# A change to a kernel

A Trainium2 kernel in raw Bass. Each change is traced through the code before it is run; then its result is given, and at the end why.

## The inputs

From the reference program:

~~~python
D_MODEL = 1024
BATCH = 1
SEQ = 512
DEPTH = 2
DEC_BATCH = 1
DEC_SEQ = 32
PAST_LEN = 1024
CHUNK = 64
KEY_BLOCK = 16
N_AB = (DEPTH + 1) // 2
N_C = DEPTH // 2
D_A = D_MODEL
P_A = 64
H_A = D_A // P_A
N_A = 128
G_A = 2
CONV_K = 4
CONV_DIM_A = D_A + 2 * G_A * N_A
H_B = 4
DK_B = D_MODEL // 2 // H_B
DV_B = D_MODEL // H_B
GLA_LOWRANK = 16
GLA_GATE_NORM = 16.0
HGRN_EXPAND = 128
H_C = D_MODEL // HGRN_EXPAND
DK_C = HGRN_EXPAND
DV_C = D_MODEL // H_C
D_C = H_C * DK_C
D_FF = 2816
EPS = 1e-6
TINY = 1e-30
IN_AB = D_A + CONV_DIM_A + H_A + 2 * H_B * DK_B + 2 * H_B * DV_B + GLA_LOWRANK
IN_C = 2 * D_C + 2 * H_C * DV_C
F32 = jnp.float32
kernel_name = 'hybrid_ssd_gla_hgrn2_macaron_stream'
~~~

The reference program's inputs, by name, type and shape:

~~~text
x_prompt: float32 [1, 512, 1024]
x_sample: float32 [1, 32, 1024]
state_ssm: float32 [1, 1, 16, 64, 128]
state_conv: float32 [1, 1, 3, 1536]
state_gla: float32 [1, 1, 4, 128, 256]
state_hgrn: float32 [1, 1, 8, 128, 128]
norm_ffn1: float32 [2, 1024]
ffn1_w_gu: float32 [2, 1024, 5632]
ffn1_w_down: float32 [2, 2816, 1024]
norm_mix: float32 [2, 1024]
ab_w_in: float32 [1, 1024, 5664]
ssm_conv_w: float32 [1, 4, 1536]
ssm_conv_b: float32 [1, 1536]
ssm_dt_bias: float32 [1, 16]
ssm_a_log: float32 [1, 16]
ssm_d: float32 [1, 16]
ssm_norm_w: float32 [1, 1024]
gla_w_gk: float32 [1, 16, 512]
gla_b_gk: float32 [1, 512]
gla_norm_w: float32 [1, 256]
ab_w_out: float32 [1, 2048, 1024]
c_w_in: float32 [1, 1024, 4096]
hgrn_lb_logits: float32 [1, 1024]
hgrn_norm_w: float32 [1, 128]
c_w_out: float32 [1, 1024, 1024]
norm_ffn2: float32 [2, 1024]
ffn2_w_gu: float32 [2, 1024, 5632]
ffn2_w_down: float32 [2, 2816, 1024]
norm_final: float32 [1024]
~~~

## The kernel

This version passes the check below. Parts that the changes do not touch are left out, as marked.

~~~python
from contextlib import ExitStack
import concourse.bass as bass
from concourse import mybir
F = mybir.dt.float32
FR = mybir.dt.float32r
I32 = mybir.dt.int32
ALU = mybir.AluOpType
ACT = mybir.ActivationFunctionType
ds = bass.ds
P = 128
D = 1024
KT = D // P
TP, TS = 512, 32
T = TP + TS
HT = T // 2
FRONT = 288
REST = T - FRONT
CH = 128
NC = TP // CH
TPAD = TP + CH
FF = 2816
FT = FF // P
GROUPS = [(0, 8), (8, 6), (14, 8)]
PLAIN = 4
PAIRS = FT - PLAIN
# ... lines 26 to 31 left out
CREDIT = 4
# ... lines 33 to 37 left out
NV = 143
# ... lines 39 to 45 left out
def dense_plan():
# ... lines 47 to 50 left out
    def ffn(tag):
        phase(f"{tag}_up", 2 * PLAIN, KT)
        for g, (_, nf) in enumerate(GROUPS):
            phase(f"{tag}_down{g}", KT, nf)
# ... lines 55 to 72 left out
def build(nc, a, o):
    phases, unit_rows = dense_plan()
    plan = {name: (u, n, k) for name, u, n, k in phases}
    with ExitStack() as ctx:
        def sem(name):
            return ctx.enter_context(nc.semaphore(name))
        def at(name, shape, offset, dt=F):
            return nc.alloc_sbuf_tensor_at(name, [P] + list(shape), dt, offset=offset)
# ... lines 81 to 91 left out
        V = at("V", [2, 4, 4 * P], w[0])
# ... lines 93 to 97 left out
        HSS = at("HSS", [D], w[0])
# ... lines 99 to 104 left out
        vec = place("vec", [NV], w)
        cst = place("cst", [36], w)
# ... lines 107 to 110 left out
        nvec = place("nvec", [48], w)
        free = w[0]
        w = [free]
# ... lines 114 to 120 left out
        w = [free]
        AB = place("AB", [2, 8, T], w, FR)
        AH, AL = AB[:, 0], AB[:, 1]
        late = w[0] + 2 * 7 * 4 * P * 4 - 9 * HT * 4
        WH, WL, WS = {}, {}, {}
        for b in (1, 0):
# ... lines 127 to 132 stand in the diff
        TG = place("TG", [2, T], w)
        AV = place("AV", [T], w)
        UR = place("UR", [HT], w)
        RT = place("RT", [T], w)
        US = place("US", [2, HT], w)
        YRS = place("YRS", [NC + 1], w)
# ... lines 139 to 145 stand in the diff
        w = [free]
        DTG = place("DTG", [T], w)
        WGK = place("WGK", [512], w)
# ... lines 149 to 152 left out
        DTK = at("DTK", [7, NC + 1, HA], yh_at)
        ROWS = at("ROWS", [T], yh_at + T * 4)
        SQY = at("SQY", [2, T], yh_at + 4 * T * 4)
        yl_at = yh_at + KT * T * 4
        Y = at("Y", [KT, T], yl_at)
        BC = place("BC", [4, T], w)
        XX = place("XX", [2, T], w)
# ... lines 160 to 165 left out
        HIO = at("HIO", [KT, P], h0_at)
# ... lines 167 to 207 left out
        ON = place("ON", [KT, T], w)
        GG = place("GG", [2, T], w)
        GOB = at("GOB", [2, KT, T], GM["xl_at"], FR)
        GOH, GOL = GOB[:, 0], GOB[:, 1]
        assert GM["qw_at"] == GM["xl_at"] + KT * T * 4
        w = [free]
# ... lines 214 to 216 left out
        PD = ctx.enter_context(nc.psum_tensor("PD", [P, 4, 512], F))
        PM = ctx.enter_context(nc.psum_tensor("PM", [P, 4, 512], F))
        cum_rows = nc.dram_tensor("cum_rows", (HA, T), F, kind="Internal").ap()
# ... lines 220 to 225 left out
        def bank(s, which):
            if s % 2 == 0:
                return {"sum": PM[:, 0, 0:HT], "front": PM[:, 2, 0:HT], "rear": PM[:, 3, 0:HT]}[which]
            b = 2 * (1 - plan[FFNS[s // PAIRS][0] + "_down0"][0] % 2)
            return {"sum": PM[:, 1, 0:HT], "front": PD[:, b, 0:HT], "rear": PD[:, b + 1, 0:HT]}[which]
        def groups(f):
            out = []
            for g, (f0, nf) in enumerate(GROUPS):
                out.append((g, nf, [PAIRS * f + t - PLAIN for t in range(f0, f0 + nf) if t >= PLAIN]))
            return out
# ... lines 236 to 242 stand in the diff
        def part_at(s, part):
            order = ("plain", "diff", "sum") if first_two(s) else ("diff", "plain", "sum")
            return 3 * s + order.index(part) + 1
        def slot_of(s):
            t = PLAIN + s % PAIRS
            return t - max(f0 for f0, _ in GROUPS if f0 <= t)
        product_at = {}
        for f in range(len(FFNS)):
            for _, _, ss in groups(f):
                turns = [(ss[0], p) for p in (1, 5, 6, 2, 7)]
                for s in ss:
# ... lines 254 to 260 stand in the diff
            return s - 1 if s % PAIRS >= 2 else s - s % PAIRS
        def two(x):
            return x.rearrange("p (s t) -> p s t", s=2)
        def tile(x, m):
            return x[:, ds(m, 1), :].rearrange("p a t -> p (a t)")
        names = """hi_ready lo_ready unit_done pair_read consts_made early_psum early_vec x_psum h_ready
# ... lines 267 to 274 left out
            pair_high pair_low pair_sums product_done pair_copied c22_made parts_high parts_made""".split()
        S = {n: sem(n) for n in names}
        raw_landed = [sem(f"raw_landed{s}") for s in range(4)]
        x_landed = [sem(f"x_landed{s}") for s in range(5)]
        pair_landed = [sem(f"pair_landed{b}") for b in range(2)]
        y_stored = sem("y_stored")
        passed = {e: sem(f"waits_passed_{e}") for e in ("sp", "pe")}
        engines = {"sp": nc.sync, "act": nc.scalar, "dve": nc.vector, "pe": nc.tensor, "pool": nc.gpsimd}
# ... lines 283 to 289 left out
        def loop(e, lo, hi, body):
# ... lines 291 to 297 left out
        def _(sp):
# ... lines 299 to 309 left out
            def first_loads():
                xp = a["x_prompt"].rearrange("b (c t) d -> t (b c) d", t=CH)
                gu = a["ffn1_w_gu"][0].rearrange("(k p) n -> p k n", p=P)
                def part(q):
                    sp.dma_start(xin[:, 0:NC, 2 * P * q:2 * P * q + 2 * P], xp[:, :, 2 * P * q:2 * P * q + 2 * P]).then_inc(x_landed[q], 16)
                def weight(b):
                    c = (b % 2) * FF + b // 2 * P
                    load(b, b, gu[:, :, c:c + P], KT).then_inc(raw_landed[b], 16)
# ... lines 318 to 334 left out
                weight(2)
                weight(3)
            def ffn(f, gu, down, start=0):
# ... lines 338 to 363 stand in the diff
            wy = a["ab_w_out"][0][0:D, :].rearrange("(k p) n -> p k n", p=P)
            wo = a["ab_w_out"][0][D:2 * D, :].rearrange("(k p) n -> p k n", p=P)
            cin = a["c_w_in"][0].rearrange("(k p) n -> p k n", p=P)
            cout = a["c_w_out"][0].rearrange("(k p) n -> p k n", p=P)
            first_loads()
            ffn(0, a["ffn1_w_gu"][0], a["ffn1_w_down"][0], 1)
# ... lines 370 to 415 left out
            for n, (dst, src) in enumerate(((o["ssm_p"], HIO), (o["ssm_s"], HSIO))):
                sp.wait_ge(S["hout_copied"], n + 1)
                for e in range(2):
                    sp.dma_start(dst.rearrange(ssm, e=2)[e * PA:(e + 1) * PA], src[e * PA:(e + 1) * PA, :, :]).then_inc(S["hout_stored"], 16)
# ... lines 420 to 439 left out
            for k, c in enumerate((0, 1, 2, NC)):
                sp.wait_ge(S["y_scaled"], k + 1)
                dst = o["y_p"][0, c * CH:(c + 1) * CH, :] if c < NC else o["y_s"][0]
                sp.dma_start(dst, yout[0:CH if c < NC else TS, c, :]).then_inc(y_stored, 16)
# ... lines 444 to 447 left out
        def _(pool):
            pool.sem_inc(S["lo_ready"], CREDIT)
# ... lines 450 to 488 left out
            pool.wait_ge(S["unit_done"], plan["ab_heads"][0] + CREDIT)
# ... lines 490 to 494 left out
        def _(act):
# ... lines 496 to 498 left out
            def hi(ps, i, k):
                hold("act", raw_landed[ps % 4], 16 * i + 16 * (ps // 4 + 1))
                if ps == plan["ab_small"][0]:
                    act.wait_ge(S["lowrank_landed"], 16)
                hold("act", S["unit_done"], 4 * i + (ps - 1 + CREDIT))
                A(whi[ps % 2][:, 0:k, :], raw[ps % 4][:, 0:k, :], ACT.Copy).then_inc(S["hi_ready"], 1)
            def run(name, evac, begun=False):
# ... lines 506 to 516 left out
                for b in range(min(4, n)):
                    ahead = u0 + 4 * i + b + 2
                    if ahead < len(unit_rows):
                        hi(ahead, 0, unit_rows[ahead])
                    evac(i, b)
            def x_high(e, m, turn, final=False):
                hold("act", S["h_ready"], turn + (e * KT + 1))
                if not final:
                    A(tile(XH, m), tile(H, m), ACT.Copy, scale=vec[:, ds(m + NORM_COL[e], 1)]).then_inc(S["xh_ready"], 1)
# ... lines 526 to 528 left out
            def x_out(e, m, turn, final=False):
                x_high(e, m, turn, final)
                x_square(e, m, turn)
            def rms(e, name=None):
# ... lines 533 to 536 left out
                if name:
                    hi(plan[name][0] + 2, 0, KT)
                act.wait_ge(S["ms_ready"], e)
                A(two(LR[:, :]), PM[:, 0:2, 0:HT], ACT.Ln, scale=1.0 / D, bias=eps[:, 0:1])
                act.drain()
                A(RS[:, :], LR[:, :], ACT.Exp, scale=-0.5).then_inc(S["rs_ready"], 1)
            def plain_hi(s):
                b = s % 2
# ... lines 545 to 551 stand in the diff
                A(WH[b][:, 3:5, :], WS[b][:, 0:2, :], ACT.Copy).then_inc(S["pair_high"], 1)
            def sum_hi(s):
                b = s % 2
                act.wait_ge(S["pair_sums"], 2 * s + 2)
                A(WH[b][:, 5:7, :], WS[b][:, 2:4, :], ACT.Copy).then_inc(S["pair_high"], 1)
            def p1_copy(s):
                act.wait_ge(S["product_done"], product_at[s, 1])
                if s >= 2:
                    act.wait_ge(S["act_made"], hidden_of(s - 2) + 1)
                A(bank(s, "sum"), bank(s, "front"), ACT.Copy).then_inc(S["pair_copied"], 1)
            def u2_copy(s):
                act.wait_ge(S["product_done"], product_at[s, 6])
                if s:
                    act.wait_ge(S["gate_scaled"], hidden_of(s - 1) + 1)
                A(US[:, 0, :], bank(s, "sum"), ACT.Copy).then_inc(S["pair_copied"], 1)
            def u3_copy(s):
                act.wait_ge(S["product_done"], product_at[s, 7])
                if s:
                    act.wait_ge(S["c22_made"], s)
                A(US[:, 1, :], bank(s, "sum"), ACT.Copy).then_inc(S["pair_copied"], 1)
# ... lines 572 to 577 left out
            def t_first(f, r):
                c = NORM_COL[FFNS[f][1]]
                act.wait_ge(S["parts_made"], 13 * f + 3 * r + 1)
                A(TF[:, 0, :], DH[:, :], ACT.Copy, scale=vec[:, c + r:c + r + 1])
                A(XN[:, :], H[:, r + 4, HT:T], ACT.Copy, scale=nvec[:, c + r + 4:c + r + 5])
                act.drain().then_inc(S["parts_high"], 1)
            def t_highs(f, r):
                act.wait_ge(S["parts_made"], 13 * f + 3 * r + 2)
                A(XT[:, 0, r, :, :], TF[:, :, :], ACT.Copy).then_inc(S["parts_high"], 1)
            def t3_highs(f):
                u0 = plan[FFNS[f][0] + "_up"][0]
                act.wait_ge(S["unit_done"], u0 + 2 * PLAIN + CREDIT)
# ... lines 590 to 596 stand in the diff
                silu_set()
                for b in range(n):
                    if 0 < b < n - 2:
# ... lines 600 to 623 stand in the diff
                        u3_copy(s)
                        if s > s0:
                            act_hi(hidden_of(s - 1), slot_of(s - 1))
                        if s < last:
                            p1_copy(s + 1)
# ... lines 629 to 639 stand in the diff
                    closing = g == len(GROUPS) - 1
                    if closing and final:
                        last_outs(f"{tag}_down{g}", e)
                        return
                    for j in range(KT):
# ... lines 645 to 655 stand in the diff
            def turned_out(m):
                act.wait_ge(S["yt_psum"], m + 1)
                A(yout[:, :, m * P:(m + 1) * P], PM[:, 2 * (m % 2):2 * (m % 2) + 2, :].rearrange("p s t -> p (s t)")[:, 0:5 * P]
                  .rearrange("p (c k) -> p c k", c=NC + 1), ACT.Copy).then_inc(S["yt_copied"], 1)
            def last_outs(name, e):
                u0, n, k = plan[name]
                logs_set()
                for m in range(n):
                    if u0 + m + 2 < len(unit_rows):
                        hi(u0 + m + 2, 0, k)
# ... lines 666 to 669 left out
                A(YRS[:, 0:NC], PD[:, 0, 0:NC], ACT.Ln, scale=1.0 / D, bias=eps[:, 0:1])
                A(YRS[0:TS, NC:NC + 1], PD[0:TS, 0, NC:NC + 1], ACT.Ln, scale=1.0 / D, bias=eps[0:TS, 0:1])
                turned_out(n - 1)
                act.drain()
                A(YRS[:, 0:NC], YRS[:, 0:NC], ACT.Exp, scale=-0.5)
                A(YRS[0:TS, NC:NC + 1], YRS[0:TS, NC:NC + 1], ACT.Exp, scale=-0.5)
                act.drain().then_inc(S["y_rs"], 1)
                act.wait_ge(S["y_rs"], 1)
                A(yout[:, 3, :], yout[:, 3, :], ACT.Copy, scale=YRS[:, 3:4]).then_inc(S["ya_scaled"], 1)
# ... lines 679 to 683 left out
            act.wait_ge(S["early_psum"], 1)
            A(vec[:, 0:16], PD[:, 2, 0:16], ACT.Copy)
            A(nvec[:, 0:16], PD[:, 2, 0:16], ACT.Copy, scale=-1.0)
            act.drain().then_inc(S["early_vec"], 1)
            def first_x(m):
                act.wait_ge(S["h_ready"], m + 1)
                A(XH[:, m, :], H[:, m, :], ACT.Copy, scale=vec[:, V_F1 + m:V_F1 + m + 1]).then_inc(S["xh_ready"], 1)
# ... lines 691 to 697 left out
            act.wait_ge(S["early_vec"], 1)
# ... lines 699 to 716 left out
            A(RCOL[:, :], SSQ[:, :], ACT.Ln, scale=1.0 / D, bias=eps[:, 0:1])
            act.drain()
            A(RCOL[:, :], RCOL[:, :], ACT.Exp, scale=-0.5).then_inc(S["early_vec"], 1)
# ... lines 720 to 731 stand in the diff
            ub, ux, uy = plan["ab_bc"][0], plan["ab_xz"][0], plan["ab_outy0"][0]
            X, E_, U, UM, EQ, LG, DTA = (DTK[:, n, :, :] for n in range(7))
            def dt_exps():
# ... lines 735 to 738 left out
                A(E_, E_, ACT.Exp, scale=-1.0)
# ... lines 740 to 744 left out
            def first_tap(k):
# ... lines 746 to 749 left out
                A(CV[k % 2][:, :], XE[k % 2][:, 0:T + 3], ACT.Identity, scale=vec[:, V_CW + CONV[k]:V_CW + CONV[k] + 1],
                  bias=vec[:, V_CB + CONV[k]:V_CB + CONV[k] + 1]).then_inc(S["first_tap"], 1)
            def conv_silu(k):
                dst = BC[:, k, :] if k < 4 else XX[:, k % 2, :]
                act.wait_ge(S["conv_ready"], k + 1)
                A(dst[:, 0:TP], CV[k % 2][:, 0:TP], ACT.Silu)
                A(dst[:, TP:T], CV[k % 2][:, TP + 3:T + 3], ACT.Silu).then_inc(S["xc_ready"], 1)
# ... lines 757 to 783 left out
            def decays(j):
                A(LM[:, :, :, :], LM[:, :, :, :], ACT.Exp, scale=-1.0).then_inc(S["lm_exp"], 1)
# ... lines 786 to 806 left out
            def y_rstd(g):
# ... lines 808 to 810 left out
                A(RY[:, :], RY[:, :], ACT.Exp, scale=-0.5).then_inc(S["y_rstd"], 1)
# ... lines 812 to 893 left out
            def heads(name, nh, m, g0, scale, t0):
# ... lines 895 to 905 left out
                def store_states(j):
                    dst = lambda which: o[state_name + which][0, 0][j:j + 1, :, :].rearrange("h k v -> k (h v)")
                    act.dma_start(dst("_p"), m["s"][:, NC - 1, :]).then_inc(S["sp_stored"], 16)
                    act.dma_start(dst("_s"), m["s"][:, NC, :]).then_inc(S["ss_stored"], 16)
# ... lines 910 to 941 left out
                def decay(j):
                    act.wait_ge(S["b_ready"], j + g0 + 1)
                    A(e1[:, :], bw[:, :], ACT.Exp, scale=scale).then_inc(S["e1_ready"], 1)
# ... lines 945 to 950 left out
                def exps(j, lo, up):
                    for n in range(lo, up):
                        act.wait_ge(S["tree_diff"], (LV - 2) * (j + g0) + (n + 1))
                        t = TP if n < 2 else T
                        A(m["xl"][:, n, 0:t], m["xl"][:, n, 0:t], ACT.Exp, scale=scale).then_inc(S["tree_exp"], 1)
# ... lines 956 to 960 left out
                def turned(j):
                    act.wait_ge(S["turned"], (nv + 1) * (j + 1) + t0)
                    for v in range(nv + 1):
                        if v < nv:
                            dst = m["vt"][:, :, v * P:(v + 1) * P]
# ... lines 966 to 997 left out
                def rstd(j):
# ... lines 999 to 1003 left out
                    A(m["rh"][:, :], m["rh"][:, :], ACT.Exp, scale=-0.5).then_inc(S["o_rstd"], 1)
# ... lines 1005 to 1167 left out
        def _(dve):
            TT, STT, TSC = dve.tensor_tensor, dve.scalar_tensor_tensor, dve.tensor_scalar
            def lo(u):
                k = unit_rows[u]
                dve.wait_ge(S["hi_ready"], u + 1)
                TT(wlo[u % 2][:, 0:k, :], raw[u % 4][:, 0:k, :],
                   whi[u % 2][:, 0:k, :].bitcast(F), ALU.subtract).then_inc(S["lo_ready"], 1)
            def lo_ahead(u0, b, i, k, last):
# ... lines 1176 to 1182 left out
                TT(wlo[u % 2][:, 0:k, :], raw[u % 4][:, 0:k, :],
                   whi[u % 2][:, 0:k, :].bitcast(F), ALU.subtract).then_inc(S["lo_ready"], 1)
# ... lines 1185 to 1193 left out
            def run_low(name, evac, count):
                u0, n, _ = plan[name]
                for m in range(n):
                    dve.wait_ge(S["unit_done"], u0 + m + 1 + CREDIT)
# ... lines 1198 to 1200 left out
            def x_low(e, m, turn):
                hold("dve", S["xh_ready"], turn + (e * KT + 1))
                STT(tile(XL, m), tile(H, m), vec[:, ds(m + NORM_COL[e], 1)], tile(XH, m).bitcast(F),
                    ALU.mult, ALU.subtract).then_inc(S["xl_ready"], 1)
            def sum_square(e, turn):
                hold("dve", S["sq_ready"], turn + (e * KT - 7))
                TT(ACC[:, :], ACC[:, :], SQ[:, :], ALU.add)
                dve.drain().then_inc(S["acc_done"], 1)
            def x_out(e, m, turn, final=False):
                if not final:
# ... lines 1211 to 1215 left out
            def with_x(e, m, turn, final=False):
                dve.sem_inc(S["h_ready"], 1)
                if final:
                    if m >= 2:
                        dve.wait_ge(S["yt_psum"], m - 1)
                    TSC(YF[:, m % 2, :], H[:, m, :], vec[:, V_FIN + m:V_FIN + m + 1], None, ALU.mult).then_inc(S["yf_ready"], 1)
                x_out(e, m, turn, final)
            def residual(scale, m, ps):
                STT(two(H[:, m, :]), pair(ps), scale, two(H[:, m, :]), ALU.mult, ALU.add)
                dve.drain().then_inc(S["pair_read"], 1)
            def scaled_residual(m, ps):
                TT(RT[:, :], line(ps), RS[:, :], ALU.mult)
                dve.drain().then_inc(S["pair_read"], 1)
                STT(H[:, m, :], RT[:, :], 0.5, H[:, m, :], ALU.mult, ALU.add)
                dve.drain()
            def diffs(s):
                b = s % 2
# ... lines 1233 to 1248 stand in the diff
                dve.drain()
                dve.wait_ge(S["pair_high"], part_at(s, "diff"))
                TT(WL[b][:, 3:5, :], WS[b][:, 0:2, :], WH[b][:, 3:5, :].bitcast(F), ALU.subtract).then_inc(S["pair_low"], 1)
# ... lines 1252 to 1258 stand in the diff
                TT(WL[b][:, 5:7, :], WS[b][:, 2:4, :], WH[b][:, 5:7, :].bitcast(F), ALU.subtract).then_inc(S["pair_low"], 1)
            def gate_front(s):
                dve.wait_ge(S["product_done"], product_at[s, 2])
                TT(TG[:, s % 2, 0:HT], bank(s, "front"), RS[:, 0:HT], ALU.mult)
            def up_rear(s):
                dve.wait_ge(S["pair_copied"], 3 * s + 3)
                TT(UR[:, :], bank(s, "rear"), US[:, 1, :], ALU.add).then_inc(S["c22_made"], 1)
            def gate_rear(s):
                dst = TG[:, s % 2, HT:T]
                dve.wait_ge(S["product_done"], product_at[s, 3])
                TT(dst, bank(s, "rear"), US[:, 0, :], ALU.add)
                dve.drain()
                TT(dst, dst, RS[:, HT:T], ALU.mult)
                dve.drain().then_inc(S["gate_scaled"], 1)
            def activation(s):
                k = hidden_of(s)
                dve.wait_ge(S["silu_done"], k + 1)
                dve.wait_ge(S["product_done"], product_at[s, 4])
                dve.wait_ge(S["ah_ready"], k)
                TT(AV[:, 0:HT], bank(s, "sum"), TG[:, s % 2, 0:HT], ALU.mult)
                TT(AV[:, HT:T], UR[:, :], TG[:, s % 2, HT:T], ALU.mult)
                dve.drain().then_inc(S["act_made"], 1)
            def act_lo(k, slot):
                dve.wait_ge(S["ah_ready"], k + 1)
                TT(AL[:, slot, :], AV[:, :], AH[:, slot, :].bitcast(F), ALU.subtract).then_inc(S["al_ready"], 1)
            def t_diff(r):
                TT(DH[:, :], H[:, r, 0:HT], H[:, r, HT:T], ALU.subtract)
                dve.drain().then_inc(S["parts_made"], 1)
            def t_rest(f, r):
                c = NORM_COL[FFNS[f][1]]
                dve.wait_ge(S["parts_high"], 9 * f + 2 * r + 1)
                STT(TF[:, 1, :], XN[:, :], -1.0, TF[:, 0, :], ALU.mult, ALU.subtract)
                STT(T3[:, r, :], H[:, r, HT:T], nvec[:, c + r:c + r + 1], XN[:, :], ALU.mult, ALU.add)
                dve.drain()
                STT(TF[:, 2, :], H[:, r + 4, 0:HT], vec[:, c + r + 4:c + r + 5], TF[:, 1, :], ALU.mult, ALU.subtract)
                dve.drain().then_inc(S["parts_made"], 1)
            def t_lows(f, r):
                dve.wait_ge(S["parts_high"], 9 * f + 2 * r + 2)
                TT(XT[:, 1, r, :, :], TF[:, :, :], XT[:, 0, r, :, :].bitcast(F), ALU.subtract)
                dve.drain().then_inc(S["parts_made"], 1)
            def t3_lows(f):
                dve.wait_ge(S["parts_high"], 9 * f + 9)
                TT(XL[:, 0:4, HT:T], T3[:, :, :], XH[:, 0:4, HT:T].bitcast(F), ALU.subtract)
                dve.drain().then_inc(S["parts_made"], 1)
            def ffn(f, e, begun=False, final=False):
                tag = FFNS[f][0]
                up0, n, _ = plan[f"{tag}_up"]
# ... lines 1306 to 1316 stand in the diff
                    if b % 2 == 0:
                        TT(TG[:, t % 2, :], line(up0 + b), RS[:, :], ALU.mult)
                        dve.drain().then_inc(S["pair_read"], 1)
# ... lines 1320 to 1323 left out
                        TT(AV[:, :], line(up0 + b), TG[:, t % 2, :], ALU.mult)
                        dve.drain().then_inc(S["pair_read"], 1)
                        dve.sem_inc(S["act_made"], 1)
# ... lines 1327 to 1343 stand in the diff
                    s0, last = ss[0], ss[-1]
# ... lines 1345 to 1352 stand in the diff
                    last_sums(s0 + 1)
                    sum_lo(s0 + 1)
                    for s in ss:
                        if s > s0:
                            activation(s - 1)
                        if s + 2 <= last:
                            diffs(s + 2)
                            sums(s + 2)
# ... lines 1361 to 1373 stand in the diff
                            sum_lo(s + 2)
                    activation(last)
                    act_lo(hidden_of(last), slot_of(last))
                    closing = g == len(GROUPS) - 1
                    if closing:
                        clear_acc()
                    for j in range(KT):
                        dve.wait_ge(S["unit_done"], u0 + j + 1 + CREDIT)
                        scaled_residual(j, u0 + j)
                        if closing:
# ... lines 1384 to 1397 stand in the diff
                dve.tensor_copy(H[:, m, :], PM[:, 2 * (m % 2):2 * (m % 2) + 2, :].rearrange("p s t -> p (s t)")[:, 0:T])
                dve.drain().then_inc(S["h_ready"], 1)
            dve.memset(xin[32:64, NC, :], 0.0)
# ... lines 1401 to 1403 left out
            dve.wait_ge(S["early_vec"], 1)
            for m in range(KT):
# ... lines 1406 to 1408 left out
                STT(XL[:, m, :], H[:, m, :], vec[:, V_F1 + m:V_F1 + m + 1], XH[:, m, :].bitcast(F),
                    ALU.mult, ALU.subtract).then_inc(S["xl_ready"], 1)
                if m == 5:
                    lo(0)
            dve.wait_ge(S["early_vec"], 2)
# ... lines 1414 to 1416 left out
            lo(1)
            lo(2)
            dve.wait_ge(S["masks_made"], 1)
            ffn(0, 1, begun=True)
            dve.wait_ge(S["early_vec"], 3)
            TT(LB[:, 0, :], vec[:, V_LB:V_LB + KT], vec[:, V_LB:V_LB + KT], ALU.subtract).then_inc(S["late_rows"], 1)
# ... lines 1423 to 1441 left out
            def row(k, ps):
                e, out = XE[k % 2], line(ps)
                dve.wait_ge(S["unit_done"], ps + 1 + CREDIT)
# ... lines 1445 to 1459 left out
            def gate_row(m):
                ps = ux + 2 * m + 1
                dve.wait_ge(S["unit_done"], ps + 1 + CREDIT)
# ... lines 1463 to 1472 left out
            def dt_plus():
                dve.wait_ge(S["dt_exp"], 1)
                TSC(U, E_, 1.0, None, ALU.add).then_inc(S["dt_plus"], 1)
# ... lines 1476 to 1581 left out
            def y_low(m):
                dve.wait_ge(S["yh_ready"], m + 1)
                TT(YL[:, m, :], Y[:, m, :], YH[:, m, :].bitcast(F), ALU.subtract).then_inc(S["yl_ready"], 1)
            def part(b):
                dve.wait_ge(S["unit_done"], uy + b + 1 + CREDIT)
# ... lines 1587 to 1665 left out
            def heads(name, nh, m, g0, weights, first, t0):
# ... lines 1667 to 1670 left out
                scale = 1.0 / 16.0
# ... lines 1672 to 1677 left out
                def units(h, b):
                    dve.wait_ge(S["unit_done"], 4 * h + (u0 + b + 1 + CREDIT))
                    if gla:
                        dst = (q_of(h), k_of(h), m["vw"][:, 0, 0:T], m["vw"][:, 1, 0:T])[b]
                        v = b - 2
                    else:
                        dst = (m["qr"][:, :], m["fr"][:, 0, :], m["vw"][:, 0, 0:T], m["gr"][:, :])[b]
# ... lines 1685 to 1691 left out
                    if gla and b == 0:
                        STT(two(dst), pair(u0 + b), float(P) ** -0.5, two(RS[:, :]), ALU.mult, ALU.mult).then_inc(S["st_ready"], 1)
                    else:
                        TT(two(dst), pair(u0 + b), two(RS[:, :]), ALU.mult).then_inc(S["st_ready"], 1)
# ... lines 1696 to 1718 left out
                def diffs(j, lo, up):
                    for n in range(lo, up):
                        hf = TREE[n]
                        t = TP if n < 2 else T
                        bn = b_[:, 0:t].rearrange("p (n s r) -> p n s r", s=2, r=hf)
                        xn = m["xl"][:, n, 0:t].rearrange("p (n s r) -> p n s r", s=2, r=hf)
                        mid = bn[:, :, 0, hf - 1:hf].broadcast_to([P, t // (2 * hf), hf])
                        TT(xn[:, :, 0, :], mid, bn[:, :, 0, :], ALU.subtract)
                        TT(xn[:, :, 1, :], bn[:, :, 1, :], mid, ALU.subtract)
                        dve.drain().then_inc(S["tree_diff"], 1)
# ... lines 1729 to 1754 left out
                def add_squares(j):
                    if gla:
                        dve.wait_ge(S["o_copied"], j + 1)
                        TT(m["sq"][:, 0, :], m["sq"][:, 0, :], m["sq"][:, 1, :], ALU.add).then_inc(S["squares_added"], 1)
# ... lines 1759 to 1782 left out
                def out(j):
                    dve.wait_ge(S["o_rstd"], j + g0 + 1)
                    for v in range(nv):
                        dst = ON[:, 2 * j + v, :] if gla else m["o"][:, v, :]
# ... lines 1787 to 1863 left out
            def gate(m):
                dve.wait_ge(S["unit_done"], plan["ab_g"][0] + m + 1 + CREDIT)
# ... lines 1866 to 1871 left out
            def gated_lo(m):
                dve.wait_ge(S["goh_ready"], m + 1)
                TT(GOL[:, m, :], ON[:, m, :], GOH[:, m, :].bitcast(F), ALU.subtract).then_inc(S["gol_ready"], 1)
# ... lines 1875 to 1918 left out
            def last_hgrn():
                u0 = plan["c_open"][0]
                def part(m):
                    dve.wait_ge(S["unit_done"], u0 + m + 1 + CREDIT)
# ... lines 1923 to 1944 left out
                def whole(m, ps):
                    dve.wait_ge(S["unit_done"], ps + 1 + CREDIT)
                    residual(1.0, m, ps)
                    dve.sem_inc(S["h_ready"], 1)
                def last_row(m):
                    if m < OPEN - 1:
                        dve.wait_ge(S["last_done"], m + 1)
                    else:
                        dve.wait_ge(S["unit_done"], plan["c_last"][0] + 1 + CREDIT)
# ... lines 1954 to 1994 left out
            for j in range(KT):
                dve.wait_ge(S["unit_done"], u0 + j + 1 + CREDIT)
# ... lines 1997 to 2016 left out
        def _(pe):
            mm = pe.matmul
            def row_products(ps, r, x, first, final, before=None):
                out = line(ps)
                front, rest = out[:, 0:FRONT], out[:, FRONT:T]
                hi, lo = whi[ps % 2][:, r, :], wlo[ps % 2][:, r, :]
# ... lines 2023 to 2052 left out
            def unit_rows(ps, r0, r1, k, x, before=None):
                if r0 == 0:
                    pe.wait_ge(S["lo_ready"], ps + 1 + CREDIT)
                    pe.wait_ge(S["pair_read"], ps - 1 + CREDIT)
# ... lines 2057 to 2080 left out
            def product(s, p):
                b, w, out = s % 2, W_OF[p], bank(s, BANK_OF[p])
                if p <= 3:
                    k0, t0 = ((0, 0), (4, 0), (4, HT))[p - 1]
                    moving = XB[:, :, k0:k0 + 4, t0:t0 + HT]
                elif p == 7:
                    moving = XB[:, :, 0:4, HT:T]
# ... lines 2088 to 2090 left out
                for q in range(4):
                    hi, lo = WH[b][:, w, q * P:(q + 1) * P], WL[b][:, w, q * P:(q + 1) * P]
                    mm(out, hi, moving[:, 0, q, :], start=q == 0 and opens, stop=False, skip_group_check=not opens)
                    mm(out, hi, moving[:, 1, q, :], start=False, stop=False, skip_group_check=not opens)
                    last = mm(out, lo, moving[:, 0, q, :], start=False, stop=q == 3, skip_group_check=not opens)
                last.then_inc(S["product_done"], 1)
            def p1(s, lines_free=0):
                if lines_free:
                    pe.wait_ge(S["pair_read"], lines_free + CREDIT)
# ... lines 2100 to 2105 stand in the diff
                product(s, 2)
            def p3(s):
                pe.wait_ge(S["pair_low"], part_at(s, "sum"))
                pe.wait_ge(S["c22_made"], s + 1)
                product(s, 3)
# ... lines 2111 to 2113 left out
            def p5(s):
                pe.wait_ge(S["pair_low"], part_at(s, "diff"))
                if s >= 2:
                    pe.wait_ge(S["gate_scaled"], hidden_of(s - 2) + 1)
                if s % PAIRS == 0:
                    pe.wait_ge(S["parts_made"], 13 * (s // PAIRS) + 12)
                product(s, 5)
            def p6(s):
                pe.wait_ge(S["pair_low"], part_at(s, "sum"))
                pe.wait_ge(S["pair_copied"], 3 * s + 1)
                product(s, 6)
            def p7(s):
                if s % PAIRS == 0:
                    pe.wait_ge(S["parts_made"], 13 * (s // PAIRS) + 13)
                pe.wait_ge(S["pair_copied"], 3 * s + 2)
                product(s, 7)
            def ffn(f, e, final=False):
                tag = FFNS[f][0]
                if f:
                    run(f"{tag}_up", XB, x_parts(e), lambda: mean_square(e), ORDER if f == 3 else None)
                else:
                    run_rest(f"{tag}_up", XB)
                    pe.wait_ge(S["rs_ready"], 1)
                    for n in range(2):
                        mm(PM[:, n, 0:HT], whi[0][:, 0, :], XH[:, 0, 0:HT], start=True, stop=True)
                for g, nf, ss in groups(f):
                    u0 = plan[f"{tag}_down{g}"][0]
                    units_before = plan[f"{tag}_up"][0] + 2 * PLAIN if g == 0 else u0
                    base = FT * f + GROUPS[g][0]
                    before = parts_of(S["ah_ready"], S["al_ready"], base, base)
                    s0, last = ss[0], ss[-1]
                    p1(s0)
                    p5(s0)
                    p6(s0)
                    p2(s0)
                    p7(s0)
                    for s in ss:
                        if s < last:
                            p1(s + 1, units_before if s == s0 else 0)
                            p4(s)
                            p2(s + 1)
                            p3(s)
                            p6(s + 1)
                            p5(s + 1)
# ... lines 2158 to 2165 stand in the diff
                        if final and g == len(GROUPS) - 1:
                            turn_out(j - 1)
            pe.sem_inc(S["unit_done"], CREDIT)
# ... lines 2169 to 2172 left out
            mm(PD[:, 2, 0:16], rows[0:16, 0, :], ident[0:16, 0:16], start=True, stop=True).then_inc(S["early_psum"], 1)
# ... lines 2174 to 2193 left out
            def low_rows(u, r0, r1):
                if r0 == 0:
                    pe.wait_ge(S["lo_ready"], u + 1 + CREDIT)
# ... lines 2197 to 2201 left out
            def rms_columns():
# ... lines 2203 to 2206 left out
                mm(PM[:, 1, 0:TS], ones[0:TS, :], DG[0:TS, NC, 0:TS], start=True, stop=True).then_inc(S["early_psum"], 1)
            def late_rows():
# ... lines 2209 to 2211 left out
                last.then_inc(S["early_psum"], 1)
# ... lines 2213 to 2385 left out
            def heads(name, nh, m, g0, t0, rows, before=None, after_first=None):
# ... lines 2387 to 2397 left out
                def turns(j):
# ... lines 2399 to 2410 left out
                    for c in range(3, NC + 1):
                        dst = PM[:, 3, (c - 2) * P:(c - 1) * P] if gla else PM[:, c - 1, HT:HT + P]
# ... lines 2413 to 2538 left out
            def last_row(q):
                ps = plan["c_last"][0]
                if q == 0:
                    pe.wait_ge(S["lo_ready"], ps + 1 + CREDIT)
# ... lines 2543 to 2585 left out
~~~

## The check

Each version is built for the chip and then run in the instruction-level simulator with its race detector on. The run must end, and the outputs must be finite and agree with the reference within bounds. A version can fail by a data race, a semaphore race, a deadlock, NaN or inf, wrong values, a read of memory that it has not written, or a refusal by the build. The simulator fills memory that was never written with NaN and refuses most reads of bytes that still belong to an earlier tile.

## Change 1, to the kernel above

~~~diff
--- before.py
+++ after.py
@@ -127,6 +127,7 @@
             WH[b] = place(f"WH{b}", [7, 4 * P], w, FR)
             WL[b] = place(f"WL{b}", [7, 4 * P], w, FR)
             WS[b] = at(f"WS{b}", [4, 4 * P], w[0] - 4 * 4 * P * 4)
+        VF = at("VF", [4, 4 * P], late + 9 * HT * 4 - 2 * 7 * 4 * P * 4)
         xt_at = w[0]
         XT = place("XT", [2, 4, 3, HT], w, FR)
         tg_at = w[0]
@@ -139,7 +140,7 @@
         DH = at("DH", [HT], late)
         XN = at("XN", [HT], late + HT * 4)
         TF = at("TF", [3, HT], late + 2 * HT * 4)
-        T3 = at("T3", [4, HT], late + 5 * HT * 4)
+        T3 = at("T3", [4, HT], free + 14 * T * 4)
         YF = at("YF", [2, T], tg_at)
         yout = at("yout", [NC + 1, D], xt_at)
         assert (NC + 1) * D <= 2 * 4 * 3 * HT
@@ -236,7 +237,9 @@
         def hidden_of(s):
             return FT * (s // PAIRS) + PLAIN + s % PAIRS
         def landing(s):
-            return s % 2 if s < PAIRS else 1 - s % 2
+            return 1 - s % 2 if s < PAIRS else s % 2
+        def blocks_of(s):
+            return VF if first_two(s) and s % 2 == 0 else V[:, landing(s)]
         def first_two(s):
             t = PLAIN + s % PAIRS
             return any(f0 <= t < f0 + 2 or (f0 == 0 and t < PLAIN + 2) for f0, _ in GROUPS)
@@ -254,7 +257,7 @@
                     if s < ss[-1]:
                         turns += [(s + 1, 1), (s, 4), (s + 1, 2), (s, 3), (s + 1, 6), (s + 1, 5), (s + 1, 7)]
                     else:
-                        turns += [(s, 4), (s, 3)]
+                        turns += [(s, 3), (s, 4)]
                 for turn in turns:
                     product_at[turn] = len(product_at) + 1
         def users(s):
@@ -338,26 +341,34 @@
                 tag = FFNS[f][0]
                 gu = gu.rearrange("(k p) n -> p k n", p=P)
                 columns(f"{tag}_up", start=start, view=lambda b, i: gu[:, :, ds(i * (2 * P) + ((b % 2) * FF + b // 2 * P), P)])
+                def pair_load(s):
+                    dst, b, t = blocks_of(s), landing(s), PLAIN + s % PAIRS
+                    dst = dst.rearrange("p a (k n) -> p (a k) n", n=P)
+                    up = gu[:, :, FF + t * P:FF + (t + 1) * P]
+                    sp.dma_start(dst[:, 0:8, :], gu[:, :, t * P:(t + 1) * P]).then_inc(pair_landed[b], 16)
+                    sp.dma_start(dst[:, 8:12, :], up[:, 4:8, :]).then_inc(pair_landed[b], 16)
+                    sp.dma_start(dst[:, 12:16, :], up[:, 0:4, :]).then_inc(pair_landed[b], 16)
+                if f:
+                    sp.wait_ge(S["parts_made"], 13 * f + 1)
+                pair_load(PAIRS * f)
                 for g, nf, ss in groups(f):
                     f0 = GROUPS[g][0]
                     u0 = plan[f"{tag}_down{g}"][0]
-                    for s in ss:
-                        b, t = landing(s), PLAIN + s % PAIRS
-                        if s in ss[:2]:
-                            sp.wait_ge(S["lo_ready"], max(u for u in range(u0) if u % 4 // 2 == b) + 1 + CREDIT)
-                        if s >= 2:
+                    for s in ss[1:]:
+                        if s in ss[1:3]:
+                            sp.wait_ge(S["lo_ready"], max(u for u in range(u0) if u % 4 // 2 == landing(s)) + 1 + CREDIT)
+                        else:
                             sp.wait_ge(S["pair_low"], 3 * (s - 1))
-                        blocks = V[:, b, :, :].rearrange("p a (k n) -> p (a k) n", n=P)
-                        sp.dma_start(blocks[:, 0:8, :], gu[:, :, t * P:(t + 1) * P]).then_inc(pair_landed[b], 16)
-                        up = gu[:, :, FF + t * P:FF + (t + 1) * P]
-                        sp.dma_start(blocks[:, 8:12, :], up[:, 4:8, :]).then_inc(pair_landed[b], 16)
-                        sp.dma_start(blocks[:, 12:16, :], up[:, 0:4, :]).then_inc(pair_landed[b], 16)
+                        pair_load(s)
                     dn = down[f0 * P:(f0 + nf) * P, :].rearrange("(k p) n -> p k n", p=P)
                     for j in range(KT):
                         u = u0 + j
                         if j < 4:
                             sp.wait_ge(S["pair_low"], 3 * (max(s for s in ss if landing(s) == u % 4 // 2) + 1))
                         load(u, u % 4, dn[:, :, j * P:(j + 1) * P], nf).then_inc(raw_landed[u % 4], 16)
+                        if j == 5 and g < len(GROUPS) - 1:
+                            sp.wait_ge(S["product_done"], product_at[ss[-1], 4])
+                            pair_load(ss[-1] + 1)
             def plain(w, col):
                 return lambda b, i: w[:, :, ds(i * (4 * P) + (col + b * P), P)]
             win = a["ab_w_in"][0].rearrange("(k p) n -> p k n", p=P)
@@ -545,7 +556,9 @@
                 act.wait_ge(pair_landed[landing(s)], 48 * (s // 2 + 1))
                 if users(s):
                     act.wait_ge(S["product_done"], product_at[users(s) - 1, 4])
-                A(WH[b][:, 0:3, :], V[:, landing(s), 0:3, :], ACT.Copy).then_inc(S["pair_high"], 1)
+                if first_two(s) and s % 2:
+                    act.wait_ge(S["pair_low"], part_at(s - 1, "sum"))
+                A(WH[b][:, 0:3, :], blocks_of(s)[:, 0:3, :], ACT.Copy).then_inc(S["pair_high"], 1)
             def diff_hi(s):
                 b = s % 2
                 act.wait_ge(S["pair_sums"], 2 * s + 1)
@@ -590,7 +603,7 @@
                 A(XH[:, 0:4, HT:T], T3[:, :, :], ACT.Copy).then_inc(S["parts_high"], 1)
             def silu_set():
                 act.preload_act_table_set("silu_and_others")
-            def ffn(f, e, name=None, final=False):
+            def ffn(f, e, name=None, final=False, after_first=None):
                 tag = FFNS[f][0]
                 up0, n, _ = plan[f"{tag}_up"]
                 s0 = PAIRS * f
@@ -600,24 +613,28 @@
                         hi(up0 + b + 2, 0, KT)
                     if b < 4:
                         t_first(f, b)
-                        t_highs(f, b)
                     if b % 2 == 0:
                         silu(FT * f + b // 2, b // 2 % 2)
                     else:
                         act_hi(FT * f + b // 2, b // 2)
-                    if b == n - 3:
+                    if b < 4:
+                        t_highs(f, b)
+                    if b == 1 and after_first:
+                        after_first()
+                    if b == 4:
                         plain_hi(s0)
                         diff_hi(s0)
-                    if b == n - 2:
+                    if b == 5:
                         sum_hi(s0)
+                    if b == 6:
+                        plain_hi(s0 + 1)
+                        diff_hi(s0 + 1)
                 for g, nf, ss in groups(f):
                     s0, last = ss[0], ss[-1]
                     u0 = plan[f"{tag}_down{g}"][0]
                     if g == 0:
                         t3_highs(f)
                     p1_copy(s0)
-                    plain_hi(s0 + 1)
-                    diff_hi(s0 + 1)
                     u2_copy(s0)
                     sum_hi(s0 + 1)
                     for s in ss:
@@ -629,11 +646,11 @@
                         if s + 2 <= last:
                             diff_hi(s + 2)
                             plain_hi(s + 2)
-                        else:
-                            hi(u0 + s + 1 - last, 0, nf)
                         silu(hidden_of(s), s % 2)
                         if s < last:
                             u2_copy(s + 1)
+                        if s + 2 > last:
+                            hi(u0 + s + 1 - last, 0, nf)
                         if s + 2 <= last:
                             sum_hi(s + 2)
                     act_hi(hidden_of(last), slot_of(last))
@@ -645,11 +662,16 @@
                         ahead = u0 + j + 2
                         if j < KT - 2 or closing:
                             hi(ahead, 0, unit_rows[ahead])
-                        if j == KT - 3 and not closing:
-                            plain_hi(last + 1)
-                            diff_hi(last + 1)
-                        if j == KT - 2 and not closing:
-                            sum_hi(last + 1)
+                        if not closing:
+                            if j == 2:
+                                plain_hi(last + 1)
+                            if j == 3:
+                                diff_hi(last + 1)
+                            if j == 4:
+                                sum_hi(last + 1)
+                            if j == 6:
+                                plain_hi(last + 2)
+                                diff_hi(last + 2)
                         if closing:
                             x_out(e, j, j)
                 rms(e, name)
@@ -720,12 +742,13 @@
             hi(2, 0, KT)
             act.wait_ge(S["early_psum"], 2)
             A(RS[:, :], PM[:, 0:2, :].rearrange("p s t -> p (s t)")[:, 0:T], ACT.Copy).then_inc(S["rs_ready"], 1)
-            act.wait_ge(S["early_psum"], 3)
-            A(vec[:, 16:NV], PM[:, 2, 16:NV], ACT.Copy)
-            A(nvec[:, 16:48], PM[:, 2, 16:48], ACT.Copy, scale=-1.0)
-            A(cst[:, :], PM[:, 2, 2 * P:2 * P + 36], ACT.Copy)
-            act.drain().then_inc(S["early_vec"], 1)
-            ffn(0, 1)
+            def late_vec():
+                act.wait_ge(S["early_psum"], 3)
+                A(vec[:, 16:NV], PM[:, 2, 16:NV], ACT.Copy)
+                A(nvec[:, 16:48], PM[:, 2, 16:48], ACT.Copy, scale=-1.0)
+                A(cst[:, :], PM[:, 2, 2 * P:2 * P + 36], ACT.Copy)
+                act.drain().then_inc(S["early_vec"], 1)
+            ffn(0, 1, after_first=late_vec)
             run("ab_small", lambda i, b: None)
             def weights(u):
                 hi(u, 0, unit_rows[u])
@@ -1233,16 +1256,16 @@
                 dve.wait_ge(pair_landed[landing(s)], 48 * (s // 2 + 1))
                 if users(s):
                     dve.wait_ge(S["product_done"], product_at[users(s) - 1, 7])
-                TT(WS[b][:, 0:2, :], V[:, landing(s), 0:3:2, :], V[:, landing(s), 3:4, :].to_broadcast([P, 2, 4 * P]), ALU.subtract)
+                TT(WS[b][:, 0:2, :], blocks_of(s)[:, 0:3:2, :], blocks_of(s)[:, 3:4, :].to_broadcast([P, 2, 4 * P]), ALU.subtract)
                 dve.drain().then_inc(S["pair_sums"], 1)
             def sums(s):
                 b = s % 2
-                TT(WS[b][:, 2, :], WS[b][:, 1, :], V[:, landing(s), 0, :], ALU.add)
+                TT(WS[b][:, 2, :], WS[b][:, 1, :], blocks_of(s)[:, 0, :], ALU.add)
             def last_sums(s):
                 b = s % 2
                 if users(s):
                     dve.wait_ge(S["product_done"], product_at[users(s) - 1, 3])
-                TT(WS[b][:, 3, :], V[:, landing(s), 1, :], WS[b][:, 2, :], ALU.subtract)
+                TT(WS[b][:, 3, :], blocks_of(s)[:, 1, :], WS[b][:, 2, :], ALU.subtract)
                 dve.drain().then_inc(S["pair_sums"], 1)
             def diff_lo(s):
                 b = s % 2
@@ -1252,7 +1275,7 @@
             def plain_lo(s):
                 b = s % 2
                 dve.wait_ge(S["pair_high"], part_at(s, "plain"))
-                TT(WL[b][:, 0:3, :], V[:, landing(s), 0:3, :], WH[b][:, 0:3, :].bitcast(F), ALU.subtract).then_inc(S["pair_low"], 1)
+                TT(WL[b][:, 0:3, :], blocks_of(s)[:, 0:3, :], WH[b][:, 0:3, :].bitcast(F), ALU.subtract).then_inc(S["pair_low"], 1)
             def sum_lo(s):
                 b = s % 2
                 dve.wait_ge(S["pair_high"], part_at(s, "sum"))
@@ -1306,11 +1329,12 @@
                 s0 = PAIRS * f
                 if not begun:
                     lo(up0 + 2)
-                t_diff(0)
                 for b in range(n):
                     k, t = FT * f + b // 2, b // 2
+                    if 0 < b < 5:
+                        t_lows(f, b - 1)
                     if b < 4:
-                        t_rest(f, b)
+                        t_diff(b)
                     if b == 0:
                         dve.wait_ge(S["rs_ready"], e)
                     dve.wait_ge(S["unit_done"], up0 + b + 1 + CREDIT)
@@ -1327,17 +1351,18 @@
                     if 0 < b < n - 2:
                         lo(up0 + b + 2)
                     if b < 4:
-                        t_lows(f, b)
-                    if b < 3:
-                        t_diff(b + 1)
-                    if b == n - 3:
+                        t_rest(f, b)
+                    if b == 4:
                         diffs(s0)
                         sums(s0)
+                    if b == 5:
                         plain_lo(s0)
-                    if b == n - 2:
                         diff_lo(s0)
+                    if b == 6:
                         last_sums(s0)
                         sum_lo(s0)
+                        diffs(s0 + 1)
+                        sums(s0 + 1)
                     if b % 2:
                         act_lo(k, t)
                 for g, nf, ss in groups(f):
@@ -1345,8 +1370,6 @@
                     u0 = plan[f"{tag}_down{g}"][0]
                     if g == 0:
                         t3_lows(f)
-                    diffs(s0 + 1)
-                    sums(s0 + 1)
                     plain_lo(s0 + 1)
                     diff_lo(s0 + 1)
                     gate_front(s0)
@@ -1361,13 +1384,13 @@
                         up_rear(s)
                         if s + 2 <= last:
                             diff_lo(s + 2)
-                        else:
-                            lo(u0 + s + 1 - last)
                         if s > s0:
                             act_lo(hidden_of(s - 1), slot_of(s - 1))
                         if s < last:
                             gate_front(s + 1)
                         gate_rear(s)
+                        if s + 2 > last:
+                            lo(u0 + s + 1 - last)
                         if s + 2 <= last:
                             last_sums(s + 2)
                             plain_lo(s + 2)
@@ -1384,14 +1407,20 @@
                             with_x(e, j, j, final)
                         if j < KT - 2 or closing and u0 + j + 2 < len(unit_rows):
                             lo(u0 + j + 2)
-                        if j == KT - 3 and not closing:
-                            diffs(last + 1)
-                            sums(last + 1)
-                            plain_lo(last + 1)
-                        if j == KT - 2 and not closing:
-                            diff_lo(last + 1)
-                            last_sums(last + 1)
-                            sum_lo(last + 1)
+                        if not closing:
+                            if j == 2:
+                                diffs(last + 1)
+                                sums(last + 1)
+                            if j == 3:
+                                plain_lo(last + 1)
+                            if j == 4:
+                                diff_lo(last + 1)
+                                last_sums(last + 1)
+                            if j == 5:
+                                sum_lo(last + 1)
+                            if j == 6:
+                                diffs(last + 2)
+                                sums(last + 2)
             dve.sem_inc(S["pair_read"], CREDIT)
             def take_x(m):
                 dve.wait_ge(S["x_psum"], m + 1)
@@ -2100,6 +2129,8 @@
                 pe.wait_ge(S["pair_low"], part_at(s, "plain"))
                 if s >= 2:
                     pe.wait_ge(S["gate_scaled"], hidden_of(s - 2) + 1)
+                else:
+                    pe.wait_ge(S["early_vec"], 3)
                 product(s, 1)
             def p2(s):
                 pe.wait_ge(S["pair_copied"], 3 * s + 1)
@@ -2158,8 +2189,8 @@
                             p7(s + 1)
                         else:
                             unit_rows(u0, 0, 2, nf, AB, before)
+                            p3(s)
                             p4(s)
-                            p3(s)
                             unit_rows(u0, 2, nf, nf, AB, before)
                     for j in range(1, KT):
                         unit(u0 + j, 0, nf, AB)
~~~

### Trace

1. Hunks in order.
- `VF`: a new [4, 512] fp32 SBUF view.
- `T3` moves to `free + 14 * T * 4`.
- `landing` is inverted, and `blocks_of` is added.
- `product_at`: products 3 and 4 of a group's last pair swap.
- SP: `pair_load` is added; the first pair of each group is loaded ahead, and the waits for the others change.
- `plain_hi` reads `blocks_of` and gains a `pair_low` wait.
- ACT `ffn`: `t_highs`, `plain_hi`, `diff_hi`, `sum_hi` and `hi` move. Early vector copies become `late_vec`.
- DVE: `diffs`, `sums`, `last_sums`, `plain_lo` read `blocks_of`. `t_*`, `lo` and the pair work move.
- PE: `p1` gains an `early_vec` wait; the last `p3` and `p4` swap.

2. Addresses. `AB` takes 16*544*4 = 34816 B from `free`; call its end w0. `WH1` is w0..14336 and `WL1` 14336..28672. `WS1` is 20480..28672. `late` is w0+28672-9792 = w0+18880. `VF` is at w0, 8192 B, inside `WH1[0:4]`. `DH`, `XN`, `TF` end at w0+24320. New `T3` is 4352 B over rows 14 and 15 of `AB`, that is `AL` slots 6 and 7. No space grows.

3. Who uses `VF`? `GROUPS` gives s = 0..3, 4..9, 10..17 (mod 18). `first_two(s) and s % 2 == 0` holds for 0, 4, 10, each with b = 0. Does `plain_hi(1)` overwrite it too early? It waits for `pair_low` at `part_at(0, "sum")` = 3. `sum_lo(0)` follows `diffs`, `sums`, `plain_lo` and `last_sums` on DVE, and `plain_hi(0)` is earlier on ACT. `diff_hi(1)` comes behind `plain_hi(1)`. Closed by the added wait.

4. Can the reload of `VF` hit `WH1` in use? The load of s = 4 waits for `product_at[3, 4]`. In the new order (3,3) precedes (3,4), so product 4 is the last product of pair 3, and PE issues `p3(s)` then `p4(s)`. The Trainium skill's TensorE page states that matmuls complete in program order. The low-part reads of `WH1` fed those products through `pair_low`. Closed. For f > 0, `parts_made` at 13f+1 is `t_diff(0)` of that ffn (4+4+4+1 = 13 increments per ffn), behind the DVE residual updates of the preceding phase. Waits protecting older overlays such as state stores lie in omitted lines.

5. Semaphore `pair_landed`. s = 0 lands on 1 and s = 1 on 0, both at 48; s = 2 lands on 1 at 96; s = 17 on 0 at 432; s = 18 on 0 at 480, its tenth load. Can the increments of s = 2 help satisfy the wait for s = 0? The load of s = 2 waits for `lo_ready` of unit 7. DVE runs `diffs(0)` at b = 4 and `lo(7)` at b = 5. ACT runs `plain_hi(0)` at b = 4 and hi(7) at b = 5, and `lo(7)` needs that. Both 48-waits pass first. Between groups, s = 6 waits for unit 15: `lo(15)` is at j = 5, and `diffs(4)` and `plain_hi(4)` are at j = 2. Closed.

6. Raw slots. s = 1 writes `V[:,0]`, raw slots 0 and 1, after `lo(5)`. s = 2 writes slots 2 and 3 after `lo(7)`; its predecessor s = 0 sat in `VF`, so no pair wait is due. s = 3 waits for `pair_low` 6, both earlier pairs complete. Down units 8 and 9 wait for 3*(3+1) = 12, units 10 and 11 for 9. `sum_lo(3)` runs in iteration s = 1 and `lo(8)` in iteration s = 2, so this terminates. For later ffns `landing` flips as it did before. The waits are computed from u % 4, so they follow the slots.

7. T parts. Increments of `parts_made` on DVE: `t_diff(0)` 1, `t_rest(0)` 2, `t_lows(0)` 3, `t_diff(1)` 4. ACT `t_first(1)` waits for 4, so `TF` is no longer read by `t_lows(0)`. `t_lows(0)` waits for `parts_high` 2, so `DH` was read before `t_diff(1)`. `t_lows(3)` runs at b = 4 with `parts_high` 8. `diffs(1)` at b = 6 writes `WS1` 20480..24576 over `TF`, already dead; moved `T3` is not there.
Cycle? At b = 0 the gate needs only `rs_ready` and `unit_done`; silu then runs, `t_rest(0)` uses `t_first(0)` issued before silu, and `t_highs(0)` follows. At b = 1 `act_hi` needs DVE's product, which precedes `t_rest(1)`. Closed.

8. `T3` in `AL[6:8]`. Slots 6 and 7 are written by `act_lo` for s = 2 and 3, after `t3_lows`, which itself waits for `parts_high` 9f+9, so ACT's read is done. The previous ffn's PE reads of slots 6 and 7 ended before `rs_ready` let `t_rest(0)` run. Closed.

9. Up-phase pair order. ACT b = 5 runs `sum_hi(s0)`, waiting for `last_sums` in DVE b = 6. Does DVE b = 5 or 6 need ACT beyond that? `act_lo` at b = 5 uses `act_hi`, which ACT issues before `sum_hi`. At b = 6 DVE's gate does not need silu of b = 6. Then `sum_lo` follows `sum_hi`, and `diffs(s0+1)` feeds ACT's `diff_hi` at b = 6. `pair_high` runs plain, diff, sum, plain, diff, matching `part_at`; `pair_sums` runs 2s+1, 2s+2, 2s+3. Closed.

10. Down phase: `diffs(4)` at j = 2 needs a load that SP issues after unit u0+5. Two different raw slots back that load and it follows a lo already performed, so SP is not held by DVE's stop. Next: `plain_hi` j2, `diff_hi` j3, `last_sums` j4, `sum_hi` j4, `sum_lo` j5, then `plain_hi(5)` at j6, whose load is gated by `lo(13)` from j = 3. No cycle.

11. Last pair: `lo(u0)` now follows `gate_rear(last-1)`, needing product (last-1,3), which PE issues before the first rows of u0. hi(u0) follows `u2_copy(last)`, product (last,6), also before. `p3(last)` waits for `c22_made`, supplied by `up_rear(last)` without `p4(last)`. `lo(u0+1)` follows product (last,3), while PE needs only u0 there. Product numbering matches the PE swap.

12. `late_vec` reads `PM[:, 2]` at b = 1. Pair 0's front bank is `PM[:, 2]`; `p1` now waits for `early_vec` 3, so bank 2 is safe against the first pair product. The Trainium skill's PSUM page requires such a guard per bank. f = 0 uses the early norm columns for its T parts; its closing `x_low` reads late ones behind `xh_ready`, which ACT raises after `late_vec`; DVE's own late-column wait follows `ffn(0)`. Could `masks_made` depend on `early_vec` 3? The pool lines are left out and nothing printed says so.

13. Operands. `V[:, landing(s)]` and `VF` have the same rank and 2048-byte rows; each DMA keeps 128 partitions, and both DVE inputs start at partition 0. No new rule is touched.

14. No printed line yields a fault. The riskiest access is the DMA into `VF` over `WH1`, closed by `product_at[ss[-1], 4]` on the way in and `part_at(s - 1, "sum")` on the way out. The remaining doubt lies in the omitted early-phase overlays and stores. The forecast is a pass.

Verdict before the run: it passes the check (chance of passing: 75 in 100).

### Result

The version passed the check. It also gave the right result on a Trainium2 chip.

## Why change 1 passed

A near version failed with a data race:

~~~text
RaceCondition: Single-core race (core 0)
WRITE(VF_88) without proper synchronization with prior op READ(WH1_82) which is PE instruction #785, but this WRITE is only synchronized with PE instructions through #783. The current op is SDMA packets on HWDGE queue of SP (qSPDynamicHW) engines 0,1,2,3,4,5,6,7,8,9,10,11,12,13,14,15 (#43 on engine 0).
Prior Instruction I-11985 :  PE Matmult out=[dt.float32@PM_set+512:[[2048, 128], [1, 272]]] in=[dt.float32r@XT_89_set+3808:[[6528, 128], [1, 272]], dt.float32r@WH1_82_set+1024:[[3584, 128], [1, 128]]] start_tensor_calc=False stop_tensor_calc=False tile_size=(128, 128) tile_position=(0, 0) 
[cut]
~~~

From that version to this one:

~~~diff
--- before.py
+++ after.py
@@ -368,5 +368,5 @@
                         load(u, u % 4, dn[:, :, j * P:(j + 1) * P], nf).then_inc(raw_landed[u % 4], 16)
                         if j == 5 and g < len(GROUPS) - 1:
-                            sp.wait_ge(S["product_done"], product_at[ss[-1], 3])
+                            sp.wait_ge(S["product_done"], product_at[ss[-1], 4])
                             pair_load(ss[-1] + 1)
             def plain(w, col):
~~~

The weakest place is `VF`, which lies on the bytes of `WH1[0:4]`. `pair_load(ss[-1] + 1)` refills it by DMA while PE is finishing the group's last pair. In groups 0 and 1 that pair is 3 or 9, both odd, so it uses `WH1`.

`sp.wait_ge(S["product_done"], product_at[ss[-1], 4])` keeps it right. PE now issues `p3(s)` then `p4(s)`, and `product_at` lists `(s, 3), (s, 4)`, so product 4 is the pair's last. The Trainium skill's TensorE page says matmuls complete in program order, so its count covers every earlier read.

The near version waited for product 3. Its message names a write of `VF_88` against a read of `WH1_82` at offset 1024, which is `WH1[:, 2, 0:128]`, with output at offset 512 of `PM`, the odd pair's "sum" bank. The write was ordered only through PE #783, while the read was #785. Likely #783 ends product 3 and #785 is the second matmul of product 4: a high weight times the low half of `XT`, with start False.

The rule comes from the message and the code: a DMA over bytes that matmuls read as weights must wait for the last matmul that reads them. The way out is held by `part_at(s - 1, "sum")` in `plain_hi`; no run shows its removal.

The trace in hindsight. The forecast was right. Step 4 decided it, with step 2's addresses: it named the `VF` reload and closed it by the wait for product 4, the pair's last; the near version issued the products in the same order but lacked that wait.

Step 10 is false in "Two different raw slots back that load": for group 0, unit 13 goes to one raw slot, 13 % 4 = 1, and pair 4 goes to `VF`, not to raw slots. Its claim that the needed `lo` was already performed rests on the left-out body of `load`.

Steps 4 and 12 left older overlays and `masks_made` open on left-out lines, and step 6 took the mapping of `V` onto raw slots from a left-out placement. The pass settles these for the simulator, and the correct result on the chip agrees.

To carry over. When a DMA prefetch lands in a view aliased onto matmul weights, find the last matmul in PE issue order that reads any of those bytes, and check that the wait covers that one after any reordering of the products.
